# A change to a kernel

A Trainium2 kernel in raw Bass. Each change is traced through the code before it is run; then its result is given, and at the end why.

## The inputs

From the reference program:

~~~python
D_MODEL = 2048
BATCH = 1
SEQ = 256
DEPTH = 1
D_SSM = D_MODEL // 2
D_ATTN = D_MODEL // 2
D_MIX = D_SSM + D_ATTN
SSM_GROUP = 16
N_SSM_GROUPS = D_SSM // SSM_GROUP
SSM_STATE = 64
DT_MIN = 1e-3
DT_MAX = 1e-1
HEAD_DIM = 128
N_HEADS = D_ATTN // HEAD_DIM
N_KV = 2
HPG = N_HEADS // N_KV
CMP_LEN = 32
CMP_STRIDE = 16
CMP_HIDDEN = 256
SLC_LEN = 64
SLC_TOPK = 16
WINDOW = 512
Q_BLOCK = 128
N_BRANCH = 3
N_BUCKETS = 32
MAX_DISTANCE = 1024
PEER_HEADS = 8
PEER_NKEYS = 128
PEER_EXPERTS = PEER_NKEYS * PEER_NKEYS
PEER_DKEY = 256
PEER_TOPK = 16
PEER_CHUNK = 128
KV_COLS = N_BRANCH * 2 * N_KV * HEAD_DIM
GATE_COLS = N_BRANCH * N_HEADS
D_IN = D_SSM + D_ATTN + KV_COLS + GATE_COLS
N_ADA = 6
EPS = 1e-6
NEG = -1e30
FORCED = 1e6
_first_inputs = first_inputs
_narrow_inputs = first_inputs
CHUNK = 64
D_A = 768
K_A = 31
POOL_WINDOWS = (2, 4, 8, 16)
N_POOL_GROUPS = 4
POOL_GROUP = 128
D_B = N_POOL_GROUPS * POOL_GROUP
D_C = 768
K_C = 3
D_IN_2 = 2 * D_A + D_B + 3 * D_C
def setup_inputs(seed=0):
    out = dict(first_inputs(seed))
    for name, value in second_inputs(seed + 1).items():
        if name != "x":
            out[name + "_2"] = value
    return out
def setup_inputs(seed=0):
    import zlib
    import numpy as np
    out = dict(_drawn_inputs(seed))
    spreads = {}
    factors = {}
    for name, (base, spread) in spreads.items():
        noise = np.random.default_rng([zlib.crc32(name.encode()), seed]).standard_normal(out[name].shape)
        drawn = base * np.exp(spread * noise) if base else spread * noise
        out[name] = __import__('jax').numpy.asarray(drawn.astype(out[name].dtype))
    for name, factor in factors.items():
        out[name] = (out[name] * factor).astype(out[name].dtype)
    return out
~~~

## The kernel

This version passes the check below. Parts that the changes do not touch are left out, as marked.

~~~python
from contextlib import ExitStack, contextmanager
import math
import numpy as np
import concourse.bass as bass
from concourse import mybir
F32 = mybir.dt.float32
F16 = mybir.dt.float16
U32 = mybir.dt.uint32
ALU = mybir.AluOpType
ACT = mybir.ActivationFunctionType
AX_X = mybir.AxisListType.X
P = 128
T = 256
D_MODEL = 2048
KT = D_MODEL // P
UNIT = 4096
HALF = UNIT // 2
# ... lines 18 to 24 stand in the diff
NSTATE_T = 32
N_CMP = 15
HEADS = 8
NEG = -1e30
EPS = 1e-6
SCALE = 128 ** -0.5
QUART_T = 32
STEP_T = 16
TOPK = 16
PAIRS = TOPK + (TOPK - 1) * (TOPK // 2)
ROWS_T = 48
GROUP_T = 8
BATCH_T = 24
DENSE_T = T - ROWS_T
STEPS = DENSE_T // STEP_T
GSCALE = 4096.0
STREAM = [("early", 68 - ADA_DOTS), ("w_out", 8), ("peer_q", 8),
          ("u0", 16), ("u1", 16), ("v0", 16), ("u2", 16), ("v1", 16), ("u3", 16), ("v2", 16), ("v3", 16),
          ("z", 17), ("gate", 24), ("abc", 8), ("w_o", 8), ("up", 32), ("down", 32)]
FIRST = {}
N_UNITS = 0
for _name, _n in STREAM:
    FIRST[_name] = N_UNITS
    N_UNITS += _n
SPLIT_0 = FIRST["w_out"] + 2
W_IN_ORDER = [0, 1, 8, 9, 2, 3, 4, 5, 6, 7, 10, 11, 12, 13]
AWAKE = {7: 4, 8: 10, 9: 4, 10: 8, 11: 8, 12: 8, 13: 8, 14: 16, 15: 0}
LATE_ADA = 29
def scan_schedule():
    out, slot = [], 0
    pairs = {2 + round(1.25 * p): p for p in range(NSTATE_T // 2)}
    sums = {}
    for p in range(1, NSTATE_T // 2, 2):
        sums.setdefault(2 + round(1.25 * p) + 3, []).append(p // 2)
    def scan():
        nonlocal slot
        slot += 1
        if slot in pairs:
            out.append(("x", pairs[slot]))
        out.extend(("y", ct) for ct in sums.get(slot, []))
    for pos, v in enumerate(W_IN_ORDER):
        if pos:
            out.append(("ada", 15 + pos))
        out.append(("half", v))
        if pos:
            scan()
        if pos == 1:
            out.append(("gate_cols", 0))
        if pos:
            out.append(("column", 15 + pos))
        if pos == 11:
            out.append(("cmp_hid", 0))
        if pos == 12:
            out.append(("cmp_out", 0))
        out.append(("unit", v))
        if pos == 0:
            out.append(("gate_rows", 0))
        else:
            scan()
        if 7 <= pos <= 10:
            out.append(("cmp", pos - 7))
    assert sum(what == "y" for what, _ in out) == 8 and sum(what == "x" for what, _ in out) == 16
    return out
EARLY = [("ada", n) for n in range(16)] + [
    ("w_in" if what == "unit" else what, n) for what, n in scan_schedule() if what in ("ada", "unit", "cmp")]
EARLY += [("ada", LATE_ADA), ("glu", 0), ("glu", 1)] + [("ada", n) for n in range(30, ADA_ROWS)]
UNIT_OF = {item: u for u, item in enumerate(EARLY)}
assert len(EARLY) == FIRST["w_out"]
def slot_of(u):
    if u < SPLIT_0:
        return (u + 2) % RING, u // RING + 1
    return u % RAW, SPLIT_0 // RING + (u - SPLIT_0) // RAW + 1
def per_turn(u):
    return 1 if u < SPLIT_0 else 2
def split_rank(u):
    return u - SPLIT_0 if u >= SPLIT_0 else None
CONST = [("c", 16), ("b_ada", 96), ("norm1_g", 16), ("norm2_g", 16), ("final_g", 16), ("g_mix", 16),
         ("g_mlp", 16), ("g_final", 16), ("beta", 16), ("lam_re", 32), ("lam_im", 32), ("log_dt", 32),
         ("d_skip", 8), ("b_glu", 8), ("b_gate", 48), ("b_glu2", 12), ("w_dw_a", 186), ("b_dw_a", 6),
         ("ln_g", 6), ("ln_b", 6), ("pool_scale", 4), ("w_dw_c", 18), ("pool_rcnt", 64)]
COL = {}
N_CONST = 0
for _name, _n in CONST:
    COL[_name] = N_CONST
    N_CONST += _n
SKEW_W = 384
ASC_0 = 255
ASC_W = 480
STATS = [16, 8, 8, 16, 32, 0, 6, 16, 16]
CHUNK = 4
def chunks_of(q):
    if q == 2:
        return [(0, 4), (4, 3), (7, 1)]
    if q in (3, 7):
        return [(0, 2), (2, 1), (3, 1)]
    if q in (4, 8):
        return [(0, 1), (1, 1)]
    return [(a, min(CHUNK, STATS[q] - a)) for a in range(0, STATS[q], CHUNK)]
STAT_CHUNK0 = [sum(len(chunks_of(p)) for p in range(q)) for q in range(len(STATS))]
# ... lines 124 to 133 stand in the diff
ORDER = ["u0", "u1", "v0", "u2", "v1", "u3", "v2", "v3"]
def route_at():
    places = [range(18, 31), list(range(33, 48)) + list(range(48, 63)), list(range(65, 80)) + list(range(80, 95)), range(96, 111)]
    return [(q, k, units[(len(units) - 1) * k // (STEPS - 1)]) for q, units in enumerate(places) for k in range(STEPS)]
ROUTE_AT = route_at()
def route_steps(name, n):
    return [(q, k) for q, k, at in ROUTE_AT if at == 16 * ORDER.index(name) + n]
def dots_at():
    out, at = [], 20.5
    for i in range(ROWS_T):
        out.append(int(2 * at))
        at += 2.8 if i % HEADS == HEADS - 1 else 1.85
    return out
DOT_HALF = dots_at()
GELU_AT = [DOT_HALF[8 * g + 7] // 2 + 1 for g in range(ROWS_T // GROUP_T)]
def products_at():
    out, at = [], 0.0
    for i in range(ROWS_T):
        at = max(at + (1.85 if i < ROWS_T - GROUP_T else 1.25), GELU_AT[i // HEADS] + 2)
        out.append(int(at))
    return out
PRODUCT_AT = products_at()
assert len(DOT_HALF) == ROWS_T
V3 = 16 * ORDER.index("v3")
EVICT_AT = [max(V3, PRODUCT_AT[BATCH_T * (b + 1) - 1] + 1) for b in range(ROWS_T // BATCH_T)]
ADD_AT = [at + 1 for at in EVICT_AT]
assert ADD_AT[1] < V3 + 15
def dot_slots(name, n, half):
    return [i for i, at in enumerate(DOT_HALF) if at == 32 * ORDER.index(name) + 2 * n + half]
def slots(table, name, n):
    return [i for i, at in enumerate(table) if at == 16 * ORDER.index(name) + n]
ROW_BUFS = 3
V_BUFS = 2
def row_loads():
    u = [(DOT_HALF[i - 1] / 2 + 1.7 if i else 0.0, "u", i) for i in range(ROWS_T)]
    v = [(PRODUCT_AT[i - V_BUFS] + 1.2 if i >= V_BUFS else PRODUCT_AT[i] - 3.0, "v", i) for i in range(ROWS_T)]
    return [load[1:] for load in sorted(u + v)]
ROW_LOADS = row_loads()
ROW_PLACE = {("u", i): (0, 16 * (i + 1)) for i in range(ROWS_T)}
ROW_PLACE.update({("v", i): (1 + i % V_BUFS, 16 * (i // V_BUFS + 1)) for i in range(ROWS_T)})
class Chain:
    def __init__(self, eng, sem):
        self.eng, self.sem, self.n, self.i, self.per = eng, sem, 0, None, 0
    def put(self, ins):
        ins.then_inc(self.sem, 1)
        self.n += 1
        return self.value()
    def value(self):
        return self.n if self.i is None else self.i * self.per + self.n
    def wait(self, back=0):
        self.eng.wait_ge(self.sem, self.value() - back)
    @contextmanager
    def loop(self, times, per, first=0):
        with self.eng.Fori(first, first + times) as i:
            n0, self.i, self.per = self.n, i, per
            self.n -= first * per
            yield i
            assert self.n - n0 + first * per == per, (self.n - n0, per)
        self.i = None
        self.n = n0 + per * times
def program(nc, xT_d, wst, cst_d, dyn1_d, dyn2_d, dyn3_d, onehot_d, bmat_d, cmat_d, urow_d, vrow_d, skew_d, hrow_d, out_d):
    ctx = ExitStack()
    with ctx:
        def sb(name, cols, dt=F32):
            return ctx.enter_context(nc.sbuf_tensor(name, [P, cols], dt))
        def sem(name):
            return ctx.enter_context(nc.semaphore(name))
        ring = sb("ring", RING * UNIT)
        A = sb("arena", 64 * T)
# ... lines 203 to 267 left out
        row_val = rs[:, 0:96].rearrange("p (g f h) -> p g f h", f=2, h=HEADS)
        dots = rs[:, 96:144].rearrange("p (g h) -> p g h", h=HEADS)
        row_index = rs[:, 144:192].bitcast(U32)
        row_of = J[:, 6144:6912]
        row_part = A[:, 14336:14848]
        row_bank = [psM[:, 0, :], psM[:, 1, :], psM[:, 3, :]]
        row_w = H[:, :].rearrange("p (c x) -> p c x", x=P)[:, :, 0:BATCH_T]
        row_out = [J[:, 6144 + 512 * b:6656 + 512 * b] for b in range(2)]
        row_tmp = W[:, 1024:1024 + KT * BATCH_T]
        x_rows = X[:, :].rearrange("p (k t) -> p k t", k=KT)[:, :, 0:ROWS_T]
        ada_row = lambda n: tiles(J, 26 + n % 2) if n < 16 else rs[:, :] if n < LATE_ADA else tiles(J, 18 + n % 2)
        ada_bank = lambda n: psW[:, 2 + n % 2, :] if n < 16 else psW[:, 2, :] if n < LATE_ADA else psM[:, 2, :]
        gate_row = tiles(J, 20)
        x_bank = [psM[:, 0, :], psM[:, 1, :], psM[:, 3, :], psW[:, 3, :]]
        proj_rank = {v: i + 1 for i, v in enumerate(W_IN_ORDER)}
        lane_sum = small[:, 20:21]
        eps_col, eps2_col = small[:, 54:55], small[:, 55:56]
        sum_x, sum_gx, square_x = tiles(A, 0), tiles(A, 1), tiles(A, 2)
        minus_half = small[:, 60:62]
        rs_cols, rs_cols2 = small[:, 56:58], small[:, 58:60]
        rs_all, rs_final = psM[:, 3, 0:T], psM[:, 2, 0:T]
        glu_s = A[:, 12288:12288 + 8 * T]
        glu_bank = lambda k: psM[:, 2 + k % 2, 0:T]
        ssm_ms, ssm_rs = psM[:, 3, T:T + 2], psM[:, 3, 0:T]
        c_row = A[:, 6144:8192]
        c_bank = [psM[:, 0, :], psM[:, 1, :], psM[:, 3, :], psW[:, 3, :]]
        ada_raw = [A[:, 0:4096], A[:, 8192:12288]]
        mxb = small[:, 0:9].rearrange("p (b c) -> p b c", b=3)
        smb = small[:, 9:18].rearrange("p (b c) -> p b c", b=3)
        gates = sb("gates", 48)[:, :].rearrange("p (q h c) -> p q h c", q=2, h=HEADS)
        cvalid = sb("cvalid", 30)[:, :].rearrange("p (q n) -> p q n", q=2)
        cbias_b = sb("cbias", 256)
        cbias = cbias_b[:, 0:240].rearrange("p (q n h) -> p q n h", q=2, n=N_CMP)
        pairs = J[:, 0:HEADS * PAIRS].rearrange("p (h x) -> p h x", h=HEADS)
        cand = J[:, 0:2048].rearrange("p (h a b) -> p h a b", h=HEADS, a=TOPK)
        sel = J[:, 2048:4096]
        val = [A[:, 15360 + 512 * qb:15616 + 512 * qb].rearrange("p (h f k) -> p h f k", h=HEADS, f=2) for qb in range(2)]
        idx = [A[:, 15616 + 512 * qb:15872 + 512 * qb].bitcast(U32) for qb in range(2)]
        idxf = sel[:, 512:768].rearrange("p (h f k) -> p h f k", h=HEADS, f=2)
        cval = sel[:, 768:896].rearrange("p (h k) -> p h k", h=HEADS)
        cidx = sel[:, 896:1024].bitcast(U32)
        part = sel[:, 1024:1280].bitcast(U32).rearrange("p (f n) -> p f n", f=2)
        partf = sel[:, 1280:1536].rearrange("p (f h k) -> p f h k", f=2, h=HEADS)
        pick = sel[:, 1536:1920].rearrange("p (f n) -> p f n", f=3)
        gsum = sel[:, 1920:1928]
        e16 = W[:, 1792:2048].bitcast(F16).rearrange("p (f t) -> p f t", f=2)
        g16 = cbias_b[:, :].bitcast(F16).rearrange("p (r t) -> p r t", r=2)
        iota16 = dyn[:, 256:384].bitcast(F16).rearrange("p (e x) -> p e x", x=2)
        hot2 = [buf.bitcast(F16).rearrange("p (t e x) -> p t e x", t=STEP_T // 2, x=2) for buf in (A[:, 13312:14336], J[:, 6144:7168])]
        first1 = W[:, 1536:1792].bitcast(F16).rearrange("p (t e x) -> p t e x", t=STEP_T // 2, x=2)
        hot1 = [buf.bitcast(F16).rearrange("p (t r e x) -> p t r e x", t=STEP_T // 2, r=2, x=2)
                for buf in (W[:, 1024:1536], dyn[:, 448:960])]
        def expert_sum(j):
            return psW[:, j, 0:2 * DENSE_T].rearrange("p (b r t) -> p r b t", r=2, t=STEP_T)
        def routed(b):
            return psM[:, b, :].rearrange("p (t e) -> p e t", t=STEP_T)
        def gated_w(b):
            return W[:, 512 * b:512 * (b + 1)].rearrange("p (e t) -> p e t", t=STEP_T)
        iota = sb("iota", P)
        diag = iota
        def key_scores(h):
            buf = J[:, 4096 + 512 * h:4096 + 512 * (h + 1)] if h < 6 else W[:, 512 * (h - 6):512 * (h - 5)]
            return buf.rearrange("p (q f n) -> p q f n", q=2, f=2)
        cst_in, dyn_in, x_in, onehot_in = sem("cst_in"), sem("dyn_in"), sem("x_in"), sem("onehot_in")
        cmat_in, skew_out, skew_in, y_out = sem("cmat_in"), sem("skew_out"), [sem(f"skew_in{h}") for h in range(HEADS)], sem("y_out")
        bmat_in = [sem(f"bmat_in{i}") for i in range(4)]
        slot_full = [sem(f"slot_full{i}") for i in range(RING)]
        raw_full = [[sem(f"raw_full{i}{half}") for half in ("a", "b")] for i in range(RAW)]
# ... lines 336 to 342 stand in the diff
        t_raw, t_hi, acts_ready = sem("t_raw"), sem("t_hi"), sem("acts_ready")
        w_used, bank_free = sem("w_used"), sem("bank_free")
        gate_row_ps, gate_row_sb, y_ps, mod_read, att_tile = (
            sem("gate_row_ps"), sem("gate_row_sb"), sem("y_ps"), sem("mod_read"), sem("att_tile"))
        row_sb, proj_sb, cmp_row_sb, hid_ps, glu_ps, glu_ev = (
            sem("row_sb"), sem("proj_sb"), sem("cmp_row_sb"), sem("hid_ps"), sem("glu_ps"), sem("glu_ev"))
        pool_const = sem("pool_const")
        dve_seq, act_seq, pool_seq = sem("dve_seq"), sem("act_seq"), sem("pool_seq")
        stat_sq, stat_used, stat_ms, stat_rs = sem("stat_sq"), sem("stat_used"), sem("stat_ms"), sem("stat_rs")
        c_ready, act_trig, dve_trig = sem("c_ready"), sem("act_trig"), sem("dve_trig")
        cmat_ready = sem("cmat_ready")
        bias_ps, bias_sb, cbias_sb = sem("bias_ps"), sem("bias_sb"), sem("cbias_sb")
        x_ps, x_read, scan_out, rotated, scan_free = sem("x_ps"), sem("x_read"), sem("scan_out"), sem("rotated"), sem("scan_free")
        diag_ready, z_ready, gates_ps, gates_sb = sem("diag_ready"), sem("z_ready"), sem("gates_ps"), sem("gates_sb")
        blk_ready, cmp_hid_sb, cmp_ps, cmp_sb = sem("blk_ready"), sem("cmp_hid_sb"), sem("cmp_ps"), sem("cmp_sb")
        mix_ready, ssm_rs_ps = sem("mix_ready"), sem("ssm_rs_ps")
        v_ps, v_sb = sem("v_ps"), sem("v_sb")
        score_ps, logit_sb, negmax, exp_sb, prob_sb = sem("score_ps"), sem("logit_sb"), sem("negmax"), sem("exp_sb"), sem("prob_sb")
        probT_ps, probT_sb, att_ps, att_sb = sem("probT_ps"), sem("probT_sb"), sem("att_ps"), sem("att_sb")
        key_ps, key_sb, topv, gexp, picked, pickT_ps, pickT_sb = (
            sem("key_ps"), sem("key_sb"), sem("topv"), sem("gexp"), sem("picked"), sem("pickT_ps"), sem("pickT_sb"))
        hot2_ready, hot1_ready, hot_used, route_used = sem("hot2_ready"), sem("hot1_ready"), sem("hot_used"), sem("route_used")
        pooled, pool_ps, pool_sb = sem("pooled"), sem("pool_ps"), sem("pool_sb")
        conv_done, ln_ps, ln_mu, ln_x, va_ready, yc_ready = (
            sem("conv_done"), sem("ln_ps"), sem("ln_mu"), sem("ln_x"), sem("va_ready"), sem("yc_ready"))
        iota_ready = sem("iota_ready")
        row_in = [sem(f"row_in{i}") for i in range(ROW_BUFS)]
        h_rep_in, h_row_ps, h_row_sb, h_row_out, index_ready, ident_ready = (
            sem("h_rep_in"), sem("h_row_ps"), sem("h_row_sb"), sem("h_row_out"), sem("index_ready"), sem("ident_ready"))
        dot_done, dot_gelu, row_w_ready, row_used, row_out_sb, row_T, rows_added = (
            sem("dot_done"), sem("dot_gelu"), sem("row_w_ready"), sem("row_used"), sem("row_out_sb"), sem("row_T"),
            sem("rows_added"))
        row_ps, masks_ready, row_of_ready, gate16_ready, row_out_clear = sem("row_ps"), sem("masks_ready"), sem("row_of_ready"), sem("gate16_ready"), sem("row_out_clear")
        rs_ps = sem("rs_ps")
        merged, out_ready, relu_sb = sem("merged"), sem("out_ready"), sem("relu_sb")
        block = ctx.enter_context(nc.Block())
        @block.sync
        def _(sp):
            def load(u, slot):
                sp.dma_start(ring[:, slot * UNIT:(slot + 1) * UNIT], wst[u, :, :]).then_inc(slot_full[slot], 16)
            for u in range(RING):
                load(u, slot_of(u)[0])
            with sp.Fori(1, SPLIT_0 // RING) as i:
                for j in range(RING):
                    s = slot_of(j)[0]
                    sp.wait_ge(w_used, i * RING + (j + 1 - RING))
                    sp.dma_start(ring[:, s * UNIT:(s + 1) * UNIT],
                                 wst[bass.ds(i * RING + j, 1), :, :].rearrange("o p n -> (o p) n"))\
                      .then_inc(slot_full[s], 16)
            def load_halves(u, s, rank):
                for p2, free in enumerate((split_half, split_done)):
                    c = slice(p2 * HALF, (p2 + 1) * HALF)
                    sp.wait_ge(free, rank - 1)
                    sp.dma_start(ring[:, s * UNIT + p2 * HALF:s * UNIT + (p2 + 1) * HALF],
                                 wst[u, :, c] if isinstance(u, int) else wst[u, :, c].rearrange("o p n -> (o p) n"))\
                      .then_inc(raw_full[s][p2], 16)
            for u in range(2):
                sp.wait_ge(w_used, SPLIT_0 - 2 + u - RING + 1)
                load(SPLIT_0 - 2 + u, slot_of(SPLIT_0 - 2 + u)[0])
            for u in range(2):
                sp.wait_ge(w_used, SPLIT_0 + u - RING + 1)
                load(SPLIT_0 + u, slot_of(SPLIT_0 + u)[0])
            n_split = N_UNITS - SPLIT_0
            with sp.Fori(1, n_split // RAW) as i:
                for s in range(RAW):
                    load_halves(bass.ds(i * RAW + (SPLIT_0 + s), 1), (SPLIT_0 + s) % RAW, i * RAW + s)
            if n_split % RAW:
                load_halves(N_UNITS - 1, (N_UNITS - 1) % RAW, n_split - 1)
# ... lines 411 to 416 left out
        def _(pe_):
# ... lines 418 to 429 left out
            def stage(name, emit, n=None, first=0, lead=1, drained=True, head=None, heads=1):
                u0 = FIRST[name] + first
                n = n if n is not None else dict(STREAM)[name] - first
# ... lines 433 to 450 left out
            def product(out, s, col, rhs, first, last):
                if not isinstance(rhs, tuple):
                    w0 = s * UNIT + col
                    return nc.tensor.matmul(out, ring[:, w0:w0 + P], rhs, start=first, stop=last)
                xh, xl = rhs
                nc.tensor.matmul(out, whi(s, col, P), xh, start=first, stop=False)
# ... lines 457 to 550 left out
            def stat_sum(q, cis=range(CHUNK)):
                if q and 0 in cis:
                    pe_.wait_ge(stat_ms, q)
# ... lines 554 to 563 left out
            def ssm_columns():
                pe_.wait_ge(stat_ms, 1)
# ... lines 566 to 576 left out
            def token_sums(q, cis):
                if 0 in cis:
                    pe_.wait_ge(stat_ms, q)
# ... lines 580 to 588 left out
            def spread(q, out, columns, signal=rs_ps):
                pe_.wait_ge(stat_ms, q + 1)
# ... lines 591 to 598 left out
            def ada_rows(n):
                s = early_slot("ada", n)
# ... lines 601 to 750 left out
            def c_rows():
                pe_.wait_ge(x_read, NSTATE_T)
                for b in range(4):
# ... lines 754 to 756 left out
                    mm.then_inc(c_row_ps, 1)
            for what, v in scan_schedule():
# ... lines 759 to 765 left out
                elif what == "ada":
# ... lines 767 to 796 left out
            pe_.wait_ge(c_row_sb, 4)
# ... lines 798 to 824 left out
            def att_out(r):
# ... lines 826 to 830 left out
                first = True
                out = psW[:, 3, 0:P]
                for b in range(2):
                    for s2 in range(qb + 1):
                        nc.tensor.matmul(out, vnat[:, b, g, s2, :],
                                         probT[r % 2][:, (2 * b + s2) * P:(2 * b + s2 + 1) * P], start=first, stop=False)
                        first = False
# ... lines 838 to 850 left out
            for r in range(16 + 3):
# ... lines 852 to 855 left out
                if r == SSM_SUM_TURN + 3:
                    spread(1, ssm_rs, rs_cols, ssm_rs_ps)
# ... lines 858 to 876 left out
            ada_column(ADA_ROWS - 1).then_inc(mod_sum, 1)
# ... lines 878 to 886 left out
            stage("w_out", from_h, first=2, n=5, drained=False)
# ... lines 888 to 891 left out
            spread(3, rs_all, rs_cols)
# ... lines 893 to 921 left out
            def gained_sum():
                pe_.wait_ge(stat_ms, 4)
# ... lines 924 to 975 left out
            spread(4, rs_all, rs_cols)
# ... lines 977 to 993 left out
            pe_.wait_ge(stat_ms, 6)
# ... lines 995 to 997 left out
            stage("gate", from_h1, first=16, n=4, drained=False)
            pe_.wait_ge(ln_mu, 1)
            stat_sum(6)
            stage("gate", from_h1, first=20, n=4, drained=False)
# ... lines 1002 to 1029 left out
            spread(7, rs_all, rs_cols)
# ... lines 1031 to 1041 left out
            spread(8, rs_all, rs_cols)
        @block.vector
        def _(v):
# ... lines 1045 to 1052 left out
            def lows(name, put, per=0, first=0, n=None):
                u0 = FIRST[name] + first
                n = n if n is not None else dict(STREAM)[name] - first
                last = u0 + n == N_UNITS
# ... lines 1057 to 1083 left out
            def inverse_rms(q):
                v.wait_ge(stat_rs, q + 1)
                v.reciprocal(rs[:, :], rs[:, :]).then_inc(stat_ms, 1)
                v.wait_ge(stat_ms, q + 1)
            def inverse_root(q, columns):
                v.wait_ge(stat_rs, q + 1)
                v.reciprocal(columns, columns).then_inc(stat_ms, 1)
# ... lines 1091 to 1251 left out
            def split(buf, k0, n, out, o0, signal):
                w = tiles(buf, k0, n).rearrange("p (m t) -> p m t", m=n)
                hl = tiles(out, o0, n).bitcast(F16).rearrange("p (m r t) -> p m r t", m=n, r=2)
                D.put(v.tensor_copy(hl[:, :, 0, :], w))
                D.wait()
                tt(hl[:, :, 1, :], w, hl[:, :, 0, :], ALU.subtract).then_inc(signal, 1)
            def ssm_norm():
                for half in range(2):
                    y = slice(half * 4 * T, (half + 1) * 4 * T)
                    v.wait_ge(glu_ev, 4 * half + 4)
                    D.put(stt(J[:, y], glu_s[:, y], 1.0, J[:, y], ALU.add, ALU.mult))
                    yield
                yield
                v.wait_ge(rotated, NSTATE_T)
                D.wait()
                squares(1, lambda a, m: tiles(J, a, m))
                yield
                yield
                v.wait_ge(stat_used, STAT_CHUNK0[1] + 2)
                ts(rs_cols, ssm_ms, 1 / (8 * P), 4 * EPS, ALU.mult, ALU.add).then_inc(stat_rs, 1)
                yield
                yield
                yield
                v.wait_ge(ssm_rs_ps, 1)
                for k in range(8):
                    D.put(stt(tiles(J, k), tiles(J, k), const("beta", k), ssm_rs, ALU.mult, ALU.mult))
                    if k % 4 == 3:
                        yield
                v.wait_ge(att_sb, 8)
                squares(2, lambda a, m: tiles(J, 8 + a, m), (0,))
                D.wait()
                split(J, 0, 4, H, 0, mix_ready)
                yield
                split(J, 4, 4, H, 4, mix_ready)
                yield
                v.wait_ge(att_sb, 14)
                squares(2, lambda a, m: tiles(J, 8 + a, m), (1,))
                yield
            v.wait_ge(gates_sb, 1)
            v.wait_ge(pool_const, 4)
            def views(r):
                nk = P * (r % 2 + 1)
                two = logit[r % 3][:, 0:512].rearrange("p (b s) -> p b s", b=2)[:, :, 0:nk]
                return nk, two, logit[r % 3][:, 512:512 + N_CMP]
            def logits(r):
                h, qb = r // 2, r % 2
                nk, two, lc = views(r)
                v.wait_ge(score_ps, r + 1)
                v.wait_ge(skew_in[h], 16)
                if r >= 3:
                    v.wait_ge(probT_ps, r - 2)
                ps = psW[:, r % 2, :].rearrange("p (b s) -> p b s", b=2)[:, :, 0:nk]
                D.put(stt(two, ps, SCALE, bias[:, h:h + 1, 256 - nk:256].to_broadcast([P, 2, nk]), ALU.mult, ALU.add))
                stt(lc, psM[:, r % 2, 0:N_CMP], SCALE, cbias[:, qb, :, h], ALU.mult, ALU.add).then_inc(logit_sb, 1)
                D.wait()
                D.put(v.tensor_reduce(mxb[:, r % 3, 0:2], two, AX_X, ALU.max))
                v.wait_ge(logit_sb, r + 1)
                D.put(v.tensor_reduce(mxb[:, r % 3, 2:3], lc, AX_X, ALU.max))
                D.wait()
                ts(mxb[:, r % 3, :], mxb[:, r % 3, :], -1.0, None, ALU.mult).then_inc(negmax, 1)
            def probs(r):
                h, qb = r // 2, r % 2
                nk, two, lc = views(r)
                v.wait_ge(exp_sb, 3 * (r + 1))
                step(v.reciprocal(smb[:, r % 3, :], smb[:, r % 3, :]))
                step(tt(smb[:, r % 3, :], smb[:, r % 3, :], gates[:, qb, h, :], ALU.mult))
                for b in range(2):
                    D.put(ts(two[:, b, :], two[:, b, :], smb[:, r % 3, b:b + 1], None, ALU.mult))
# ... lines 1320 to 1326 stand in the diff
            side = ssm_norm()
            v.wait_ge(c_row_sb, 4)
            for d in range(DOTS_AHEAD):
                ada_dot(d)
            for r in range(16 + 1):
                if r < 16:
                    logits(r)
                if r >= 1:
                    probs(r - 1)
                first = DOTS_AHEAD + sum(DOTS_AT[0:r])
                for d in range(first, first + DOTS_AT[r]):
                    ada_dot(d)
                if r >= GLU_TURN:
                    next(side)
            assert next(side, "end") == "end"
            v.wait_ge(att_sb, 16)
            squares(2, lambda a, m: tiles(J, 8 + a, m), (2,))
            inverse_rms(2)
            for k in range(8):
                stt(tiles(J, 8 + k), tiles(J, 8 + k), const("beta", 8 + k), rs[:, :], ALU.mult, ALU.mult).then_inc(att_tile, 1)
            v.wait_ge(att_tile, 8)
            split(J, 8, 8, H, 8, mix_ready)
            v.wait_ge(mod_sum, 3)
            dots_0 = 2 * ADA_ROWS
            late = 2 * LATE_ADA
            D.put(tt(mod[:, late:dots_0], psM[:, 2, 384 + late:384 + dots_0], const("b_ada", late, dots_0 - late), ALU.add))
            step(tt(mod[:, dots_0:96], mod[:, dots_0:96], const("b_ada", dots_0, 96 - dots_0), ALU.add))
            D.put(ts(mod[:, 36:48], mod[:, 36:48], 1 / WSCALE, None, ALU.mult))
            D.put(ts(mod[:, 80:96], mod[:, 80:96], 1 / WSCALE, None, ALU.mult))
            D.wait()
            def norm_split(q, col, shift, before):
                v.wait_ge(rs_ps, {3: 1, 4: 2, 7: 4}[q])
                def lo(k):
                    v.wait_ge(t_hi, before + k + 1)
                    w = tiles(W, k % 8)
                    if shift is None:
                        ins = tt(halves(H, k)[1], w, halves(H, k)[0], ALU.subtract)
                    else:
                        ins = stt(halves(H, k)[1], w, mod[:, shift + k:shift + k + 1], halves(H, k)[0], ALU.add, ALU.subtract)
                    ins.then_inc(h_tile, 1)
                for k in range(KT + 2):
                    if k < KT:
                        if k >= 8:
                            v.wait_ge(h_tile, before + k - 7)
                        stt(tiles(W, k % 8), tiles(X, k), col(k), rs_all, ALU.mult, ALU.mult).then_inc(t_raw, 1)
                    if k >= 2:
                        lo(k - 2)
            v.wait_ge(x_in, 32)
            def residual_w_out(j):
                v.wait_ge(w_used, FIRST["w_out"] + j + 1)
                for m in range(2):
                    k = 2 * j + m
                    ins = stt(tiles(X, k), psW[:, (j + 2) % 4, m * T:(m + 1) * T], mod[:, 32 + k:33 + k], tiles(X, k),
                              ALU.mult, ALU.add)
                ins.then_inc(bank_free, 1)
            step(stt(affine[:, :], mod[:, 64:80], 1.0, const("norm2_g", 0, 16), ALU.add, ALU.mult))
            for j in range(8):
                low(SPLIT_0 + j, parts=(0,))
                if j < 7:
                    residual_w_out(j)
                    add_squares(3, "w_out", j)
                    low(SPLIT_0 + j, parts=(1,))
            last_residual("w_out", 1, lambda k: mod[:, 32 + k:33 + k])
            inverse_root(3, rs_cols)
            norm_split(3, lambda k: affine[:, k:k + 1], 48, 0)
            low(SPLIT_0 + 7, parts=(1,))
            D.put(tt(affine[:, :], const("final_g", 0, KT), const("final_g", 0, KT), ALU.mult))
            D.wait()
# ... lines 1395 to 1530 left out
            def hot(q, n):
# ... lines 1532 to 1538 left out
                def numbers(first, w):
                    return iota16[:, first:first + w, :].unsqueeze(1).to_broadcast([P, STEP_T // 2, w, 2])
# ... lines 1541 to 1656 left out
            inverse_root(4, rs_cols)
# ... lines 1658 to 1770 left out
            inverse_root(7, rs_cols)
# ... lines 1772 to 1808 left out
            inverse_root(8, rs_cols)
# ... lines 1810 to 1814 left out
        def _(a):
            act = a.activation
            S = Chain(a, act_seq)
            def root(q):
# ... lines 1819 to 1821 left out
                elif q in (3, 4, 7, 8):
                    out, src = rs_cols, psM[:, 2:4, 0:1].rearrange("p b o -> p (b o)")
# ... lines 1824 to 1827 left out
                act(out, src, ACT.Sqrt, scale=1.0 / (min(STATS[q] or KT, KT) * P), bias=eps).then_inc(stat_rs, 1)
# ... lines 1829 to 1855 left out
            def his(name, put, n=None, first=0, head=False):
                u0 = FIRST[name] + first
                n = n if n is not None else dict(STREAM)[name] - first
                last = u0 + n == N_UNITS
# ... lines 1860 to 1878 left out
            def take(name, put, n=None, first=0, loop=True):
                u0 = FIRST[name] + first
                n = n if n is not None else dict(STREAM)[name] - first
# ... lines 1882 to 1907 left out
            def take_row(n):
                a.wait_ge(w_used, UNIT_OF[("ada", n)] + 1)
# ... lines 1910 to 1950 left out
            for what, n in scan_schedule():
                if what == "unit":
# ... lines 1953 to 1956 left out
                    if n == W_IN_ORDER[-1]:
                        for b in range(4):
                            a.wait_ge(c_row_ps, b + 1)
                            act(c_row[:, 512 * b:512 * (b + 1)], c_bank[b], ACT.Copy).then_inc(c_row_sb, 1)
                    take_proj(n)
                elif what == "ada":
# ... lines 1963 to 1972 left out
                elif what == "y":
# ... lines 1974 to 1978 left out
                    if n == 5:
                        for i in range(2):
                            a.dma_start(ada_raw[i], wst[N_UNITS + i, :, :]).then_inc(ada_in[i], 16)
# ... lines 1982 to 2085 left out
            for q in range(1, 4):
# ... lines 2087 to 2092 left out
                if q < 3:
                    first = 32 * DENSE_T * ((q + 1) % 2)
                    u0 = FIRST[f"u{q + 1}"]
                    for n in range(16):
                        hi(u0 + n + 2, parts=(0,))
                        a.wait_ge(w_used, u0 + n + 1)
                        take_u(None, first + 2 * DENSE_T * n, n % 4).then_inc(bank_free, 1)
# ... lines 2100 to 2136 left out
                              scale=1 / WSCALE)
                ins.then_inc(bank_free, 1)
                hi(FIRST["gate"] + n + 2, parts=(1,))
                if n == 15:
                    a.wait_ge(yc_ready, 1)
                    a.wait_ge(pool_ps, 1)
                    for g in range(4):
                        act(tiles(J, g), psM[:, g // 2, (g % 2) * T:(g % 2 + 1) * T], ACT.Copy,
                            scale=const("pool_scale", g)).then_inc(pool_sb, 1)
                if n == 20:
                    root(6)
                    a.wait_ge(ln_x, 1)
                    for k in range(6):
                        act(tiles(J, 12 + k), tiles(A, 54 + k), ACT.Silu, scale=const("ln_g", k), bias=const("ln_b", k))\
                            .then_inc(va_ready, 1)
            his("abc", None)
            his_norm("w_o", 7, 2, None)
            def relu(i, j):
                a.wait_ge(relu_sb, i * 4 + (j + 1))
                if isinstance(i, int) and j == 0:
                    act(tiles(W, 0), psW[:, 0, 0:T], ACT.Relu, scale=HSCALE / WSCALE)
                    return act(tiles(W, 1), psM[:, 0, 0:T], ACT.Relu, scale=HSCALE / WSCALE)
                return act(tiles(W, 2 * j, 2), psW[:, j, :], ACT.Relu, scale=HSCALE / WSCALE)
            his("up", relu, head=True)
            his("down", None)
            root(8)
        @block.gpsimd
        def _(g):
            G = Chain(g, pool_seq)
            g.dma_start(cst[:, :], cst_d).then_inc(cst_in, 16)
            g.dma_start(onehot, onehot_d).then_inc(onehot_in, 16)
            g.dma_start(X[:, :], xT_d.rearrange("p k t -> p (k t)")).then_inc(x_in, 16)
            G.put(g.memset(ident[:, :], 0.0))
            G.put(g.memset(minus_half, -0.5))
            G.put(g.memset(eps_col, EPS))
            G.put(g.memset(eps2_col, EPS * EPS))
            G.put(g.memset(cvalid.rearrange("p q n -> p (q n)"), 1.0))
            g.memset(ones[:, :], 1.0).then_inc(pool_const, 2)
            G.wait()
            g.affine_select(out=ident[:, :], in_=ident[:, :], compare_op=ALU.not_equal, fill=1.0, base=0,
                            pattern=[[-1, P]], channel_multiplier=1).then_inc(pool_const, 1)
            g.affine_select(out=cvalid, in_=cvalid, compare_op=ALU.is_ge, fill=0.0, base=-31,
                            pattern=[[P, 2], [-16, N_CMP]], channel_multiplier=1).then_inc(pool_const, 1)
            g.sem_inc(bank_free, 4 + FIRST["w_out"])
            g.sem_inc(scan_free, 2)
            g.sem_inc(hot_used, 2)
            g.sem_inc(merged, 1)
            g.sem_inc(relu_sb, 4)
            g.sem_inc(route_used, 2)
            s, n = slot_of(UNIT_OF[("w_in", W_IN_ORDER[0])])
            g.wait_ge(slot_full[s], 16 * n)
            g.dma_start(dyn[:, 0:960], dyn1_d).then_inc(dyn_in, 16)
            g.wait_ge(h_first, KT)
            g.dma_start(cmat, cmat_d).then_inc(cmat_in, 16)
            g.wait_ge(bias_sb, HEADS)
            g.dma_start(skew_d.rearrange("h p w -> p h w"), skew_sb.rearrange("p (h w) -> p h w", h=HEADS))\
             .then_inc(skew_out, 16)
            t3 = W[:, 1024:1536].rearrange("p (r t) -> p r t", r=2)
            t4 = W[:, 1536:2048].rearrange("p (r t) -> p r t", r=2)
            for n in range(NSTATE_T):
                w = scanb[:, n % 2, :, :]
                g.wait_ge(scan_out, n + 1)
                G.put(g.tensor_tensor(t3, w, tab[:, n, 0:1, :].to_broadcast([P, 2, T]), ALU.mult))
                g.tensor_tensor(t4, w, tab[:, n, 1:2, :].to_broadcast([P, 2, T]), ALU.mult).then_inc(scan_free, 1)
                G.wait()
                g.wait_ge(scan_free, n + 3)
                G.put(g.tensor_tensor(tab[:, n, 0, :], t3[:, 0, :], t4[:, 1, :], ALU.subtract))
                g.tensor_tensor(tab[:, n, 1, :], t3[:, 1, :], t4[:, 0, :], ALU.add).then_inc(rotated, 1)
# ... lines 2205 to 2213 stand in the diff
            g.iota(iota[:, :], pattern=[[1, P]], base=0, channel_multiplier=0,
                   allow_small_or_imprecise_dtypes=True).then_inc(iota_ready, 1)
            g.wait_ge(iota_ready, 1)
            def row_load(kind, i):
                buf, _ = ROW_PLACE[kind, i]
                g.indirect_dma_start(row_buf[buf], None, (urow_d if kind == "u" else vrow_d)[:, :],
                                     bass.IndirectOffsetOnAxis(ap=row_index[:, i:i + 1], axis=0)).then_inc(row_in[buf], 16)
            def h_load(i):
                g.dma_start(h_rep, bass.AP(hrow_d.tensor, i * GROUP_T * D_MODEL, [[D_MODEL, GROUP_T], [0, TOPK], [1, D_MODEL]]))\
                 .then_inc(h_rep_in, 16)
            g.wait_ge(h_row_sb, 4)
            g.dma_start(hrow_d, h_row).then_inc(h_row_out, 16)
            g.wait_ge(h_row_out, 16)
            g.wait_ge(index_ready, 1)
            g.wait_ge(picked, 2)
            g.wait_ge(pickT_ps, 2)
            for kind, i in ROW_LOADS:
                if kind == "u":
                    if i:
                        g.wait_ge(dot_done, i)
                    if i % HEADS == 0:
                        h_load(i // HEADS)
                elif i >= V_BUFS:
                    g.wait_ge(row_used, i - V_BUFS + 1)
                row_load(kind, i)
            g.wait_ge(row_used, ROWS_T)
            g.dma_start(dyn[:, 0:512], dyn3_d).then_inc(dyn_in, 16)
            g.wait_ge(bank_free, FIRST["z"] + 4 + 11)
            zb = [tiles(J, 18 + q) for q in range(4)]
            ping = [tiles(A, 60 + q) for q in range(4)]
            pong = [tiles(W, q) for q in range(4)]
            cur = zb
            for level in range(4):
                d = 1 << level
                nxt = ping if level % 2 == 0 else pong
                for q in range(level, 4):
                    G.put(g.tensor_copy(nxt[q][:, 0:d], cur[q][:, 0:d]))
                    G.put(g.tensor_tensor(nxt[q][:, d:T], cur[q][:, d:T], cur[q][:, 0:T - d], ALU.add))
                G.wait()
                q, w = level, 2 << level
                o = nxt[q]
                G.put(g.tensor_tensor(o[:, 0:w], o[:, 0:w], const("pool_rcnt", 16 * q, w), ALU.mult))
                G.put(g.tensor_scalar(o[:, w:T], o[:, w:T], 1.0 / w, None, ALU.mult))
                G.wait()
                ins = g.tensor_tensor(ping[q], o, zb[q], ALU.subtract)
                if level < 3:
                    G.put(ins)
                    G.wait()
                else:
                    ins.then_inc(pooled, 1)
                cur = nxt
def bass_skew(skew_d, h):
    return bass.AP(skew_d.tensor, 127 + h * P * SKEW_W, [[SKEW_W - 1, P], [P * SKEW_W, 1], [1, T]])
def bucket_onehot():
    def bucket(n):
        scaled = np.log(np.float32(max(n, 16)) / np.float32(16)).astype(np.float32) / np.float32(math.log(1024 / 16))
        large = 16 + int(np.float32(scaled) * np.float32(16))
        return n if n < 16 else min(large, 31)
    out = np.zeros((33, SKEW_W + ASC_W), np.float32)
    for c in range(SKEW_W):
        d = 255 - c
        out[32 if d < 0 else bucket(d), c] = 1
    for c in range(ASC_W):
        d = c - ASC_0
        out[32 if d < 0 else bucket(d), SKEW_W + c] = 1
    return out
def units_a(w):
    n = w.shape[1]
# ... lines 2282 to 2293 left out
def layout(i):
# ... lines 2295 to 2303 left out
    early = {"ada": units_a(f["w_ada"][0]), "w_in": units_m(w_in[:, 0:3584]), "glu": glu,
# ... lines 2305 to 2307 left out
    wst = np.concatenate([
# ... lines 2309 to 2312 left out
        units_m(f["w_up_2"][0]), units_b(f["w_down_2"][0]), units_d(f["w_ada"][0])[ADA_ROWS:]], axis=0)
# ... lines 2314 to 2351 left out
    arrays = {"xT": xT, "wst": wst, "cst": cst, "dyn1": dyn1, "dyn2": dyn2, "dyn3": dyn3, "onehot": onehot,
# ... lines 2353 to 2367 left out
~~~

## The check

Each version is built for the chip and then run in the instruction-level simulator with its race detector on. The run must end, and the outputs must be finite and agree with the reference within bounds. A version can fail by a data race, a semaphore race, a deadlock, NaN or inf, wrong values, a read of memory that it has not written, or a refusal by the build. The simulator fills memory that was never written with NaN and refuses most reads of bytes that still belong to an earlier tile.

## Change 1, to the kernel above

~~~diff
--- before.py
+++ after.py
@@ -18,7 +18,7 @@
 RING = 4
 RAW = 2
 ADA_UNITS = 48
-ADA_ROWS = 40
+ADA_ROWS = 36
 ADA_DOTS = ADA_UNITS - ADA_ROWS
 WSCALE = 256.0
 HSCALE = 1 / 8
@@ -124,10 +124,10 @@
 def turn_fillers(r):
     if r < 4:
         return [("glu", 2 * r), ("glu", 2 * r + 1)]
-    first = 30 + (10 * (r - 4) + 14) // 15
-    return [("ada", n) for n in range(first, 30 + (10 * (r - 3) + 14) // 15)]
-DOTS_AHEAD = 4
-DOTS_AT = [0, 1, 1, 1, 1, 1, 1, 0, 1, 1, 1, 1, 0, 0, 0, 0, 2]
+    first = 30 + ((ADA_ROWS - 30) * (r - 4) + 14) // 15
+    return [("ada", n) for n in range(first, 30 + ((ADA_ROWS - 30) * (r - 3) + 14) // 15)]
+DOTS_AHEAD = 8
+DOTS_AT = [0, 1, 1, 1, 1, 1, 1, 1, 1, 1, 1, 1, 1, 0, 0, 0, 4]
 assert DOTS_AHEAD + sum(DOTS_AT) == 2 * ADA_DOTS
 GLU_TURN = 4
 SSM_SUM_TURN = 8
@@ -336,7 +336,7 @@
         hi_done, split_done, lanes_ready, tab_ready = sem("hi_done"), sem("split_done"), sem("lanes_ready"), sem("tab_ready")
         split_half, half_used = sem("split_half"), sem("half_used")
         mod_sum = sem("mod_sum")
-        c_row_ps, c_row_sb, ada_dots, ada_in = sem("c_row_ps"), sem("c_row_sb"), sem("ada_dots"), [sem(f"ada_in{i}") for i in range(ADA_DOTS)]
+        c_row_ps, c_row_sb, ada_dots, ada_in = sem("c_row_ps"), sem("c_row_sb"), sem("ada_dots"), [sem(f"ada_in{i}") for i in range(4)]
         route_hi, first1_ready = sem("route_hi"), sem("first1_ready")
         va_split, pool_split = sem("va_split"), sem("pool_split")
         h_tile, h_first = sem("h_tile"), sem("h_first")
@@ -1320,7 +1320,7 @@
                 stt(lc, lc, smb[:, r % 3, 2:3], cvalid[:, qb, :], ALU.mult, ALU.mult).then_inc(prob_sb, 1)
             def ada_dot(d):
                 i, m = d // 2, d % 2
-                v.wait_ge(ada_in[i], 16)
+                v.wait_ge(ada_in[i] if i < 2 else ada_in[2 + i % 2], 16 * max(i // 2, 1))
                 raw = ada_raw[i % 2][:, m * HALF:(m + 1) * HALF]
                 c = 2 * ADA_ROWS + d
                 v.tensor_tensor_reduce(raw, raw, c_row, 1.0, 0.0, ALU.mult, ALU.add, mod[:, c:c + 1]).then_inc(ada_dots, 1)
@@ -2205,9 +2205,10 @@
                 g.wait_ge(rotated, n + 1)
             for i in range(2, ADA_DOTS):
                 g.wait_ge(ada_dots, 2 * i - 2)
-                g.dma_start(ada_raw[i % 2], wst[N_UNITS + i, :, :]).then_inc(ada_in[i], 16)
-            g.wait_ge(stat_rs, 2)
-            g.tensor_tensor(rs_cols, rs_cols, minus_half, ALU.pow).then_inc(stat_ms, 1)
+                g.dma_start(ada_raw[i % 2], wst[N_UNITS + i, :, :]).then_inc(ada_in[2 + i % 2], 16)
+                if i == 9:
+                    g.wait_ge(stat_rs, 2)
+                    g.tensor_tensor(rs_cols, rs_cols, minus_half, ALU.pow).then_inc(stat_ms, 1)
             g.wait_ge(att_sb, 16)
             g.dma_start(X[:, :], xT_d.rearrange("p k t -> p (k t)")).then_inc(x_in, 16)
             g.dma_start(dyn[:, 0:256], dyn2_d).then_inc(dyn_in, 16)
~~~

### Trace

1. Hunks in diff order.
 - `ADA_ROWS` 40 → 36, so `ADA_DOTS` 8 → 12. This moves `FIRST`, `N_UNITS`, `SPLIT_0`, the `mod` columns and the `wst` indices.
 - `turn_fillers` spreads `ADA_ROWS - 30` units. `DOTS_AHEAD` goes 4 → 8 and `DOTS_AT` changes.
 - `ada_in` becomes a list of four semaphores.
 - `ada_dot` waits on a shared semaphore at multiples of 16.
 - On gpsimd, loads for i = 2..11 signal `ada_in[2 + i % 2]`, and the `pow` on `rs_cols` moves inside the loop at `i == 9`.

2. Unit counts. "early" = 68 - 12 = 56. `EARLY` holds 16 ada, then 13 ada, 14 w_in and 4 cmp from the schedule, then `LATE_ADA`, two glu, and ada 30..35: 16 + 31 + 1 + 2 + 6 = 56. The assert `len(EARLY) == FIRST["w_out"]` holds. The remaining stream is 265 units, so `N_UNITS` = 321 (325 before). The tail `units_d(...)[ADA_ROWS:]` supplies 12 units, so `wst[N_UNITS + i]` runs 321..332 of 333. In bounds.

3. Does the ring keep its phase? `SPLIT_0` = 58 (62 before); both are 2 mod 4 and 0 mod 2.
 - The sync loop `sp.Fori(1, SPLIT_0 // RING)` is now 1..13 and loads units 4..55; then come 56, 57 and 58, 59.
 - Slots of 56 and 57 are 2 and 3; slots of 58 and 59 are 0 and 1.
 - Slot 0 received units 2, 6, ..., 54, which is 14 loads. Unit 58 is the 15th, and `slot_of(58)` returns 58 // 4 + 0 + 1 = 15. Agreement.
 - `n_split` = 321 - 58 = 263, unchanged. The `bank_free` seed `4 + FIRST["w_out"]` follows the constant.

4. Fillers. With 6(r-4)+14 over 15: r=4 gives ada 30, r=6 gives 31, r=9 gives 32, r=11 gives 33, r=14 gives 34, r=16 gives 35, and other turns are empty. Each of 30..35 appears once. The old table also had empty turns (r=6) and finished at r=17, so the new last unit falls inside the PE's `range(16 + 3)`. How PE and ACT consume the fillers lies in lines left out. `ada_column(ADA_ROWS - 1)` still names the last row.

5. Dot counts. `DOTS_AT` has 17 entries: 0, twelve ones, three zeros, 4. Then 8 + 16 = 24 = 2·12, so the assert holds. Dots 0..7 run ahead, d = 7 + r at turns 1..12, and 20..23 at r=16.

6. Do the four semaphores count correctly? i=0 and 1 are loaded by ACT on `ada_in[0]` and `ada_in[1]`, and the wait is 16·max(0,1) = 16. For i=2 the wait is `ada_in[2]` ≥ 16; i=3 is `ada_in[3]` ≥ 16; i=4 is `ada_in[2]` ≥ 32; i=10 is `ada_in[2]` ≥ 80, the fifth load there (2, 4, 6, 8, 10); i=11 is the fifth on `ada_in[3]`, also 80.

7. Can two loads on one semaphore overlap, so that increments of the later fill the earlier wait? The Trainium skill's DMA page warns that a sum over two DMAs in flight can pass before the first has landed. Load i waits `ada_dots` ≥ 2i - 2, which includes both dots of i-2 (numbers 2i-4 and 2i-3). Those dots waited for the full count of load i-2. So load 4 is issued only after load 2 has reached 16 and been read. At most one is in flight per semaphore. The line `g.wait_ge(ada_dots, 2 * i - 2)` closes both this and the overwrite of `ada_raw[i % 2]`.

8. Deadlock at the front? Dots 4..7 now sit before turn 0 and need loads 2 and 3, issued by gpsimd after its scan loop. That loop waits on `scan_out`, `scan_free` and its own `rotated`; `scan_free` ≥ n+3 is met by the seed 2 plus n+1 increments. The producer of `scan_out` is not printed. Vector also needs `c_row_sb` 4 first; PE's `c_rows` waits `x_read` ≥ 32, so the x side is consumed by then. Load 2 needs 2 dots (d=0,1, from ACT's loads) and load 3 needs 4. No printed wait there depends on `logits(0)`.

9. The moved `pow`. Gpsimd reaches i=9 when `ada_dots` ≥ 16, that is d=15 at r=8. It then waits `stat_rs` ≥ 2, put by `ssm_norm`. Its steps start at r=4: two halves at r=4,5, an empty step at 6, `squares(1)` at 7, empty at 8, the `ts(rs_cols...)` at 9. Between r=8 and that point vector runs d=16, which needs load 8; load 8 waits 14 dots and precedes i=9 in the queue. So no cycle. PE's `spread(1)` at turn 11 waits `stat_ms` ≥ 2, and vector's wait on `ssm_rs_ps` is at r=12. d=18 and 19 at r=11,12 use load 9, issued before the `stat_rs` wait. Loads 10 and 11 need 18 dots (r=10) and 20 dots (r=12), used at r=16.

10. Had the pow stayed after the loop, load 11 would need d=19 at r=12, where vector's dots come before `next(side)`; so the placement at i=9 is simply earlier. `i == 9` occurs once in 2..11, so `stat_ms` still rises by one. Operands are the same SBUF pair `rs_cols`, `minus_half`.

11. `mod` bytes. `dots_0` = 72; dots write columns 72..95, PSUM gives 58..71 from `psM[:, 2, 442:456]`. Rows 29..35 cover 58..71 exactly. Columns 72..79, formerly from PSUM, now get `b_ada` in the `step(tt(mod[:, dots_0:96]...))`, before `D.wait()` and the read `mod[:, 64:80]` in `affine`. The 80..95 rescale still follows the add.

12. Are the final dots complete before that add? No `ada_dots` wait is printed on vector, but after the r=16 dots come `inverse_rms(2)`'s wait on `stat_ms` 3 and `v.wait_ge(att_tile, 8)`, both on later vector instructions. The skill describes the VectorE queue as strict FIFO and says a held-by-semaphore read is safe; the completion of eight later instructions on that queue stands between.

13. Lifetime of raw buffer 0. The old i=6 ended at r=11; now i=10 keeps A[:, 0:4096] live until r=16. Which printed line writes there at r=12..16? `glu_s` starts at 12288, `c_row` is 6144..8191, `split` writes H, and the norms work on J. The destination of `squares`, and of `logit` and `probT`, is left out. However, `squares(1)` at r=7 and the softmax buffers of earlier turns already lived beside an active raw buffer 0. Raw buffer 1 was already live to r=16. No printed conflict appears.

14. Weighing. All counts, slots, waits and columns agree. The riskiest new access is the reuse of one semaphore for five loads into `ada_raw`; `g.wait_ge(ada_dots, 2 * i - 2)` closes it. What remains is the longer life of raw buffer 0 against unprinted lines. The forecast is a pass.

Verdict before the run: it passes the check (chance of passing: 85 in 100).

### Result

The version passed the check. It also gave the right result on a Trainium2 chip.

## Why change 1 passed

A near version deadlocked:

~~~text
DeadlockException: Deadlock detected!
simulate(): machine quiescent with 13 timeline(s) still parked — deadlock:
  Core 0: PL waits for DVE, DVE waits for PE, PE waits for PL.
  The program has branches, so an instruction said to be still to come may never run.
  Core 0: PL is stuck at I-28995 (DMACopy, kernel.py:2208): ada_dots (Sem136) is 19 and must be >= 20. DVE I-29585 (ISA, kernel.py:1326) would add 1, but comes 12 instructions after I-22342, where DVE is stuck; 4 more instructions would add to it.
[cut]
~~~

From that version to this one:

~~~diff
--- before.py
+++ after.py
@@ -2207,6 +2207,7 @@
                 g.wait_ge(ada_dots, 2 * i - 2)
                 g.dma_start(ada_raw[i % 2], wst[N_UNITS + i, :, :]).then_inc(ada_in[2 + i % 2], 16)
-            g.wait_ge(stat_rs, 2)
-            g.tensor_tensor(rs_cols, rs_cols, minus_half, ALU.pow).then_inc(stat_ms, 1)
+                if i == 9:
+                    g.wait_ge(stat_rs, 2)
+                    g.tensor_tensor(rs_cols, rs_cols, minus_half, ALU.pow).then_inc(stat_ms, 1)
             g.wait_ge(att_sb, 16)
             g.dma_start(X[:, :], xT_d.rearrange("p k t -> p (k t)")).then_inc(x_in, 16)
~~~

The place most easily broken is where gpsimd forms `rs_cols` with `ALU.pow`.

The near version ran it after the load loop. Its last load, i = 11, waits for `ada_dots` at 20, which dot 19 supplies at vector turn 12. The message shows that stop: `ada_dots (Sem136) is 19 and must be >= 20`. The missing dot comes 12 instructions after vector's stuck point, and the 4 later adds are dots 20 to 23.

Vector waits for PE, likely at `v.wait_ge(score_ps, r + 1)` for r = 12; the printed part of the message names no semaphore there. PE waits for PL, likely in `spread(1, ssm_rs, rs_cols, ssm_rs_ps)` at turn 8 + 3 = 11, which waits for `stat_ms` at 2. Only the pow supplies that count.

With `if i == 9:`, load 9 needs 16 dots, reached with dot 15 at turn 8. The pow then waits only for `stat_rs` at 2, given by `ssm_norm` at turn 9. PE gets `stat_ms` without dot 19, so the cycle is gone.

In the old kernel the pow could stand after the loop. Its last load, i = 7, needed 12 dots, and dot 11 ran at turn 9, before PE's turn 11.

The rule comes from the code's waits and the message.

The trace in hindsight. Step 9 decided it: the pow needs 16 dots and `stat_rs` 2, both available by turn 9, before PE's turn 11 needs `stat_ms` 2.

Step 10 is false in "so the placement at i=9 is simply earlier". After the loop, the pow waits behind load 11, which needs 20 dots, and dot 19 stands at turn 12. PE stops at turn 11 for that pow, so vector cannot reach dot 19. A place ahead of load 11's wait is required, as the near run shows. Step 14 therefore ranks the shared `ada_in` semaphores as riskiest, while the pow's place was.

Steps 4, 8 and 13 rested partly on left-out lines: filler use, the producer of `scan_out`, and other users of raw buffer 0. The passing run settles those doubts for the simulator; the chip run gave the right result.

To carry over. When a load loop on an in-order queue gains trips, check which engine needs the instruction placed after the loop, and whether that engine must advance before the loop's last wait can be met.
